# A change to a kernel

A Trainium2 kernel in raw Bass. Each change is traced through the code before it is run; then its result is given, and at the end why.

## The inputs

From the reference program:

~~~python
D_MODEL = 1024
BATCH = 1
SEQ = 512
DEPTH = 1
EPS = 1e-6
NEG = -1e30
A_HEADS = 8
A_KV_HEADS = 2
A_HEAD_DIM = 64
WINDOW = 128
BLOCK = 128
N_BUCKETS = 32
MAX_DISTANCE = 128
B_HEADS = 8
Q_LORA = 384
KV_LORA = 256
NOPE_DIM = 64
ROPE_DIM = 32
V_DIM = 64
ROPE_THETA = 10000.0
A_WIDTH = A_HEADS * A_HEAD_DIM
B_WIDTH = B_HEADS * V_DIM
MIX_WIDTH = A_WIDTH + B_WIDTH
IN_SPLITS = (A_WIDTH, A_KV_HEADS * A_HEAD_DIM, A_KV_HEADS * A_HEAD_DIM, Q_LORA, KV_LORA, ROPE_DIM)
IN_WIDTH = sum(IN_SPLITS)
N_EXPERTS = 16
EXPERT_FF = 1024
CAPACITY_FACTOR = 2
GRID_W = 64
CTX_LEN = 256
N_MIXERS = 2
A_HEADS_2 = 4
A_DK = 128
A_DV = 256
N_DIR = 2
CHUNK = 64
D_FF = 2816
A_PROJ = 2 * A_HEADS_2 * A_DK + A_HEADS_2 * A_DV + D_MODEL + 2 * N_DIR * A_HEADS_2
N_A = sum(1 for i in range(DEPTH) if i % N_MIXERS == 0)
N_B = DEPTH - N_A
_drawn_inputs = setup_inputs
def setup_inputs(seed=0):
    out = dict(first_inputs(seed))
    for name, value in second_inputs(seed + 1).items():
        if name != "x":
            out[name + "_2"] = value
    return out
def setup_inputs(seed=0):
    import zlib
    import numpy as np
    out = dict(_drawn_inputs(seed))
    spreads = {}
    factors = {'a_sink': 8.0,
     'b_mod_2': 3.183,
     'g_mix_2': 3.853,
     'g_ffn_2': 5.35,
     'a_head_gain_2': 8.0,
     'f_b_conv_2': 8.0}
    for name, (base, spread) in spreads.items():
        noise = np.random.default_rng([zlib.crc32(name.encode()), seed]).standard_normal(out[name].shape)
        drawn = base * np.exp(spread * noise) if base else spread * noise
        out[name] = __import__('jax').numpy.asarray(drawn.astype(out[name].dtype))
    for name, factor in factors.items():
        out[name] = (out[name] * factor).astype(out[name].dtype)
    return out
~~~

## The kernel

This version passes the check below. Parts that the changes do not touch are left out, as marked.

~~~python
from contextlib import ExitStack
import math
import numpy as np
import concourse.bass as bass
from concourse import mybir
F32 = mybir.dt.float32
F32R = mybir.dt.float32r
ALU = mybir.AluOpType
ACT = mybir.ActivationFunctionType
AX = mybir.AxisListType
P = 128
S = 512
D = 1024
NT = S // P
KD = D // P
HALF = 512
AH, AKV, AD = 8, 2, 64
CQ, CKV, ROPE, NOPE, VD = 384, 256, 32, 64, 64
BH, BW = 8, 96
# ... lines 20 to 22 left out
NEXP, CAP, PAIRS = 16, 64, 8
# ... lines 24 to 27 left out
CTXN = 256
NCT = CTXN // P
ALLN = CTXN + S
# ... lines 31 to 33 left out
SLOT = 2048
# ... lines 35 to 38 left out
XR = 24576
PERS = 28672
T16 = 33280
Z = 37376
QKV = 43136
SPARE = 51328
WORDS = 53190
SHARED = {
# ... lines 47 to 53 stand in the diff
    "dve_moe": "x_selcur x_onehot x_GT x_xe_d x_xT_d x_gcol x_act x_ye_d x_ylo x_add",
    "pe_mlstm": "pe_kr pe_rg pe_mb pe_Ms pe_St pe_Mo pe_yT pe_w2",
    "pe_ffn": "pe_hF pe_up pe_dn",
    "act_stats": "ssq1 rs1s sqBq sqBk st2s sqA sqG rO2 ssq2 rs2s ssq3 rs3s rsAs rsMs ssq4 rs4s ssq5 rs5s",
# ... lines 58 to 64 stand in the diff
    "pool_mlstm": "vone kp dmm qs yo",
    "pool_ffn": "hl gl_lo",
    "dve_stats": "rs1e rs1 stA stA_e stA_r stC_e stC_r st2r st2e st2i rO1 rO3 rs2e rs2 rs3e rs3 rsAe rsA rsMe rsM rs4e rs4 rs5h rs5e rs5",
    "dve_setup": "csil0 ones cols0 cols cols2 bvec qcols",
# ... lines 69 to 75 stand in the diff
    "pe_ctx": "pe_hcT pe_vc",
    "dve_proj": "xs hT hT_m hcT_m gsel0 gsel plo wg_lo gl gc gabs lf bc cc mm bm Gr Mn cn ql v_d mcol Rb",
# ... lines 78 to 90 left out
    def inc(self, name, key=0, by=1):
        shared = SEM_OF.get(name, name)
        self.count[shared] = self.count.get(shared, 0) + by
        self.here[name, key] = self.count[shared]
        return self.sem(name), by
    def at(self, name, key=0):
        return self.sem(name), self.value(name, key)
# ... lines 98 to 102 left out
def constants():
    ident = np.eye(P, dtype=np.float32)
    slot = np.tile(np.arange(1, CAP + 1, dtype=np.float32), (P, 1))
    slotc = (np.arange(P) % CAP + 1).astype(np.float32)[:, None]
    pos = np.arange(S, dtype=np.float32)
    freqs = (10000.0 ** (-np.arange(0, ROPE, 2, dtype=np.float32) / ROPE)).astype(np.float32)
    ang = (pos[:, None] * freqs[None, :]).astype(np.float32)
# ... lines 110 to 117 left out
    hot[bucket[inside], np.nonzero(inside)[0]] = 1.0
    outside = np.tile(np.where(inside, 0.0, NEG).astype(np.float32), (P, 1))
# ... lines 120 to 126 stand in the diff
    vc_dram = nc.dram_tensor("ctx_values_dram", (P, NCT * HALF), F32, kind="Internal").ap()
    bvec_dram = nc.dram_tensor("bias_rows_dram", (AH, P, S), F32, kind="Internal").ap()
    ctx = ExitStack()
    with ctx:
        M = Marks(nc, ctx, known)
        inc, at = M.inc, M.at
        base = -(-nc.sbuf_base // 32) * 32
        SB = ctx.enter_context(nc.sbuf_tensor("sb", [P, WORDS], F32))
# ... lines 135 to 142 left out
        CONV = place("conv", SPARE, 3 * S, F32)
        PS = ctx.enter_context(nc.psum_tensor("ps", [P, 8 * HALF], F32))
        def sb(off, *shape):
            n = int(np.prod(shape))
            v = SB[:, off:off + n]
            if len(shape) == 2:
                return v.rearrange("p (a b) -> p a b", a=shape[0])
            if len(shape) == 3:
                return v.rearrange("p (a b c) -> p a b c", a=shape[0], b=shape[1])
            return v
        def view(v, *shape):
            return v.rearrange("p (a b) -> p a b", a=shape[0])
        def bank(b, n=HALF):
            return PS[:, b * HALF:b * HALF + n]
# ... lines 157 to 161 left out
        ident, slot_row, slot_col, cosT, sinT = small(P), small(CAP), small(1), small(4, 16), small(4, 16)
        col1, col2 = small(P), small(P)
# ... lines 164 to 170 left out
        ssq, rs = small(16), small(16)
# ... lines 172 to 175 left out
        mc = small(2, 48)
        gs1, gs2, gsc = small(8), small(8), small(8)
        wr = small(KD, 16)
# ... lines 179 to 183 left out
        sm4 = small(8)
        aff = small(NT, 16)
        posT = small(NT, 16)
        tmp64 = small(NT, 16)
        max8 = small(2, 8)
# ... lines 189 to 191 left out
        MODROW = where[0]
        modrow = small(3, HALF)
        vrow = small(2, P)
        csil = small(KD, 32)
# ... lines 196 to 203 left out
        x_res = sb(XR, NT, D)
# ... lines 205 to 213 left out
        bias = sb(QKV + 4096, AH, 384)
# ... lines 215 to 218 left out
        oT_hi = [R_LOW[:, 8192 + k * S:8192 + (k + 1) * S] for k in range(4)] \
            + [place(f"r_oh{k}", o, S, F32R)[:, :] for k, o in enumerate((Z + 4096, Z + 4608, Z + 5120, SPARE))]
# ... lines 221 to 224 left out
        pB = [sb(o, S) for o in (SPARE, SPARE + S, SPARE + 2 * S, Z + 4096)]
# ... lines 226 to 228 left out
        qkT_hi, qkT_lo = ([[place(f"r_{part}{j}{h}", o + 1024 * n + 512 * j, S, F32R)[0:BW, :] for j in range(2)]
                           for h, o in enumerate((Z, Z + 2048, RING + 6 * SLOT, RING + 7 * SLOT))] for n, part in enumerate(("bh", "bl")))
# ... lines 231 to 233 left out
        rO = mxA[:, 0:8]
        h2 = sb(Z, NT, D)
# ... lines 236 to 241 stand in the diff
        SLOT_AT = [RING + SLOT * n for n in range(12)] + [T16, T16 + SLOT]
        RING_AT = SLOT_AT[10:14] + [MODROW, QKV + 6144] + SLOT_AT[0:10]
        ring = [sb(o, 2, D) for o in RING_AT]
        posr = place("r_posr", TABS, S, F32R)[0:16, :]
        selcur = place("r_selcur", SELCUR, P, F32R)[0:16, :]
        h2hi = [place(f"r_h2hi{t}", QKV + t * D, D, F32R) for t in range(NT)]
        h2lo = [place(f"r_h2lo{t}", Z + t * D, D, F32R) for t in range(NT)]
# ... lines 249 to 255 left out
        GT = place("r_gt", SPARE, S, F32R)
        sil = act = sb(SPARE + 512, S)
        onehot = view(place("r_onehot", SPARE + 1024, NT * P, F32R)[:, :], NT)
# ... lines 259 to 263 left out
        krc = sb(SPARE, NCT, MH * MDK)
        xc = [sb(SLOT_AT[6], D), sb(SLOT_AT[6] + D, D)]
        hcT = sb(SLOT_AT[7], KD, CTXN)
# ... lines 267 to 356 left out
        bank_of = {}
        EXPERT_ORDER = [("g", 0), ("u", 0), ("g", 1), ("u", 1), ("y", 0), ("y", 1)]
        @block.tensor
        def _(pe):
            owner = {}
            turn = [0]
            def claim(b, *freed_by):
                for m in owner.get(b, ()):
                    pe.wait_ge(*at(*m))
                owner[b] = freed_by
                return b
            def nb(key, *freed_by, banks=8):
                b = turn[0] % banks
                turn[0] += 1
                bank_of[key] = claim(b, *freed_by)
                return b
# ... lines 373 to 380 left out
            for t in range(NT):
                pe.wait_ge(*at(f"x_in{t}"))
                half, odd = divmod(t, 2)
                for k in range(KD):
# ... lines 385 to 387 left out
                    tr = pe.transpose(bank(b)[:, (k % 2) * 256 + odd * P:(k % 2) * 256 + (odd + 1) * P],
# ... lines 389 to 391 left out
            def keep_busy(b, count):
                for _ in range(count):
                    pe.matmul(bank(b), ident, x_res[:, 0, 0:HALF], start=True, stop=True)
# ... lines 395 to 425 left out
            for j in range(10):
                freed = ("qT_" + "da"[j % 2], j) if j < 4 else ("kz", 3) if j == 4 else ("cT", j - 5)
                b = nb(("T", j), freed)
                for t in range(NT):
# ... lines 430 to 434 left out
                    tr = pe.transpose(bank(b)[:, t * P:(t + 1) * P], src, ident)
# ... lines 436 to 451 left out
            def mod_half(m):
                k, half = divmod(m, 2)
                pe.wait_ge(*at(f"w_mod{m % 5}", m))
                for j2 in range(6):
                    r, j = divmod(6 * half + j2, 4)
                    mm = pe.matmul(PS[32 * j:32 * j + 32, (5 + r) * HALF:(6 + r) * HALF], csil[:, k, :],
                                   w_mod[m % 5][:, j2 * HALF:(j2 + 1) * HALF], start=(k == 0), stop=(k == KD - 1),
                                   skip_group_check=True)
# ... lines 460 to 465 left out
            for b in range(8):
# ... lines 467 to 473 left out
                for i in range(4):
                    x = nb(("At", b, i), ("ptA_" + "da"[i % 2], (b, i)), banks=5)
                    pe.wait_ge(*at("Ap", (b, i)))
                    for kk in range(nk):
                        tr = pe.transpose(bank(x)[:, kk * P:(kk + 1) * P], pA[:, 4 * (b % 2) + i, kk * P:(kk + 1) * P], ident)
# ... lines 479 to 508 left out
            def turn_mod():
                for r in range(3):
                    x = fixed(5 + r, ("mc", r), ("mc", r))
                    pe.wait_ge(*at("modrow", r))
                    for q in range(4):
                        tr = pe.transpose(bank(x)[:, q * P:(q + 1) * P], modrow[:, r, q * P:(q + 1) * P], ident)
# ... lines 515 to 518 left out
            def b_heads(h):
                for j, src in enumerate((qb, kb)):
                    x = fixed(5 + j, ("bT", h, j), (("ql_b", "kl_b")[j], h))
                    for t in range(NT):
                        tr = pe.transpose(PS[0:BW, x * HALF + t * P:x * HALF + (t + 1) * P], src[:, t, h * BW:(h + 1) * BW], ident)
                    tr.then_inc(*inc("pe_bT", (h, j)))
            def first_heads():
# ... lines 526 to 528 left out
                for t in range(NT):
# ... lines 530 to 532 left out
                    for h in range(2):
                        for j, src in enumerate((qb, kb)):
                            x = bank_of["bT", h, j]
                            tr = pe.transpose(PS[0:BW, x * HALF + t * P:x * HALF + (t + 1) * P], src[:, t, h * BW:(h + 1) * BW], ident)
# ... lines 537 to 547 left out
            def b_values(g):
                x = fixed(7, ("Bo", g), ("oTb", g))
                for kk in range(NT):
                    for e in range(2):
# ... lines 552 to 554 left out
                        mm = pe.matmul(PS[64 * e:64 * e + 64, x * HALF:x * HALF + 256], vb[:, kk, h * VD:(h + 1) * VD],
                                       pT[g % 2][e][:, kk, :], start=(kk == 0), stop=(kk == NT - 1), skip_group_check=True)
# ... lines 557 to 569 left out
            for u in range(32):
# ... lines 571 to 574 left out
                for kk in range(NT):
                    tr = pe.transpose(bank(x)[:, kk * P:(kk + 1) * P], pB[u % 4][:, kk * P:(kk + 1) * P], ident)
                tr.then_inc(*inc("pe_Bt", u))
                if u == 24:
                    turn_mod()
                if u % 8 in (0, 3) and u < 24:
                    b_heads(u // 8 * 2 + u % 8 // 3 + 2)
# ... lines 582 to 589 stand in the diff
                        if t == 0 and hf == 0:
                            pe.wait_ge(*at("wol", k))
                            pe.wait_ge(*at("oTl", k))
# ... lines 593 to 602 stand in the diff
                        o = k % 2 * CTXN + tt * P
                        tr = pe.transpose(bank(x)[:, o:o + P], xc[tt][:, k * P:(k + 1) * P], ident)
                    if k % 2:
                        tr.then_inc(*inc("pe_hcT", k // 2))
            def turn_affinities():
                x2 = nb("affT", ("affT", 0), banks=7)
                pe.wait_ge(*at("aff"))
# ... lines 610 to 619 stand in the diff
                        mm = pe.matmul(bank(bank_of["vc", tt]), hcT[:, k, tt * P:(tt + 1) * P], w_vc[:, k, :],
                                       start=(k == 0), stop=(k == KD - 1))
                        if k == KD // 2 - 1 and tt == NCT - 1:
# ... lines 623 to 665 stand in the diff
            tr.then_inc(*inc("pe_posT"))
            def gather(i):
                pe.wait_ge(*at("x_onehot", i))
                for hf in range(2):
                    claim(6 + hf, ("x_xe_" + "da"[hf], i))
                    for t in range(NT):
                        if i == 0:
                            pe.wait_ge(*at("h2hi", t))
                            pe.wait_ge(*at("h2lo", t))
                        for part in (h2hi, h2lo):
                            mm = pe.matmul(bank(6 + hf), onehot[:, t, :], part[t][:, hf * HALF:(hf + 1) * HALF],
                                           start=(t == 0 and part is h2hi), stop=(t == NT - 1 and part is h2lo))
                    mm.then_inc(*inc("x_pe_xe", (i, hf)))
                claim(5, ("x_gcol", i))
                for t in range(NT):
                    mm = pe.matmul(bank(5, 16), onehot[:, t, :].bitcast(F32), aff[:, t, :], start=(t == 0), stop=(t == NT - 1))
                mm.then_inc(*inc("x_pe_g", i))
            def turn_xe(i):
                pe.wait_ge(*at("x_xe_d", i))
                pe.wait_ge(*at("x_xe_a", i))
                for j in range(2):
                    claim(6 + j, ("x_xT_" + "da"[j], i))
                    for q in range(4):
                        tr = pe.transpose(bank(6 + j)[:, q * P:(q + 1) * P], xe[:, 512 * j + q:512 * (j + 1):4], ident)
                    tr.then_inc(*inc("x_pe_xT", (i, j)))
            def turn_act(i, e):
                claim(3, ("x_aT", (i, e)))
                pe.wait_ge(*at("x_act", (i, e)))
                for fb in range(4):
                    tr = pe.transpose(bank(3)[:, fb * P:(fb + 1) * P], act[:, fb:512:4], ident)
# ... lines 696 to 769 left out
            for t in range(NT):
# ... lines 771 to 774 left out
                for k in range(KD):
                    x = nb(("hT", k), ("hT_a" if k in T_ACT else "hT", k)) if t == 0 else bank_of["hT", k]
                    tr = pe.transpose(bank(x)[:, t * P:(t + 1) * P], xn[:, t, k * P:(k + 1) * P], ident)
                    if t == NT - 1:
                        tr.then_inc(*inc("pe_hT", k))
            def first_keys():
# ... lines 781 to 789 left out
                for k in range(KD):
                    pe.wait_ge(*at(("hT_l", "hT_m")[k % 2], k))
                    for h in range(2):
                        mm = pe.matmul(bank(bank_of["kl", h]), w_h[:, k, h * P:(h + 1) * P], hT_lo[k], start=False, stop=(k == KD - 1),
                                       skip_group_check=True)
# ... lines 795 to 814 left out
            def m_turn_keys(h):
                x = nb(("kr", h), ("kr", h))
                pe.wait_ge(*at("kl", h))
                for n in range(NT):
                    tr = pe.transpose(bank(x)[:, n * P:(n + 1) * P], kTm[:, h, n * P:(n + 1) * P], ident)
                tr.then_inc(*inc("pe_kr", h))
            def m_columns():
# ... lines 822 to 825 left out
                for n, rows in enumerate(blocks):
                    tr = pe.transpose(bank(x)[:, n * 36:(n + 1) * 36], rows, ident[0:36, 0:36])
# ... lines 828 to 1051 left out
        def _(eng):
            act_ = nc.scalar.activation
            def copy(o, i_, scale=1.0, bias=0.0):
                return act_(o, i_, ACT.Identity, bias=bias, scale=scale)
            v1 = vrow[:, 0, :]
            eng.wait_ge(*at("vrow0"))
            def rows(dst, r, name, n):
                eng.dma_start(dst[r:r + n, :], I[name].rearrange("a (r c) -> (a r) c", c=P)).then_inc(*inc("vec1_in", "last", 16))
# ... lines 1060 to 1069 left out
            def x_turned(half, ks):
                for k in ks:
                    eng.wait_ge(*at("pe_xT", (half, k | 1)))
                    copy(xT_hi[k][:, half * 256:(half + 1) * 256], bank(4 * half + k // 2)[:, (k % 2) * 256:(k % 2 + 1) * 256],
                         scale=col1[:, C_LN1 + k:C_LN1 + k + 1]).then_inc(*inc("xT_h", (half, k)))
# ... lines 1075 to 1134 left out
            for n in range(4):
                g, e = divmod(n, 2)
                copy(kz[64 * e:64 * e + 64, g, :], bank(bank_of["T", 4])[64 * g:64 * g + 64, :],
                     scale=col2[64 * g:64 * g + 64, C_AK:C_AK + 1]).then_inc(*inc("kz", n))
# ... lines 1139 to 1155 left out
            for b in range(8):
# ... lines 1157 to 1170 left out
                for e in range(2):
                    a = copy(oT[:, 2 * g + e, n * P:(n + 1) * P], bank(bank_of["Ao", b])[:, e * P:(e + 1) * P],
                             scale=col1[:, C_OA + 2 * g + e:C_OA + 2 * g + e + 1])
# ... lines 1174 to 1210 left out
            def b_out(g):
# ... lines 1212 to 1216 left out
                copy(oT[:, 4 + g // 2, g % 2 * 256:(g % 2 + 1) * 256], bank(bank_of["Bo", g], 256),
                     scale=col1[:, C_OB + g // 2:C_OB + g // 2 + 1]).then_inc(*inc("oTb", g))
# ... lines 1219 to 1227 left out
            for r in range(3):
                eng.wait_ge(*at("pe_mod", 15))
# ... lines 1230 to 1251 left out
            for k in range(4, KD):
                wo_round(k)
# ... lines 1254 to 1283 stand in the diff
                        if tt:
                            eng.wait_ge(*at("ssqc", tt - 1))
                        act_(sb(SLOT_AT[7], D), xc[tt], ACT.Square, accum_out=ssq[:, 12 + tt:13 + tt]).then_inc(*inc("ssqc", tt))
                if t == 1:
# ... lines 1288 to 1298 stand in the diff
            def x_rows(i):
# ... lines 1300 to 1304 left out
            def y_rows(i, e):
                eng.wait_ge(*at("x_used", 24 * i + 16 + 4 * e + 3))
                b = 1 + e
                copy(ye[64 * e:64 * e + 64, 0:HALF], PS[0:64, b * HALF:(b + 1) * HALF]).then_inc(*inc("x_ye_a", (i, e)))
# ... lines 1309 to 1536 left out
            for q, (kind, j) in enumerate(PIECES):
# ... lines 1538 to 1541 left out
                for f in (2 * j, 2 * j + 1) if kind == "up" else ():
# ... lines 1543 to 1547 left out
                    copy(conv[:, f % 3, :], bank(bank_of["gate", f]), scale=col2[:, C_CONV + NF + f:C_CONV + NF + f + 1],
                         bias=col2[:, C_BCONV + f:C_BCONV + f + 1]).then_inc(*inc("cv1", f))
# ... lines 1550 to 1567 left out
        def _(eng):
# ... lines 1569 to 1799 left out
            mean_eps(rO[:, 4:8], bank(7, 4), HALF).then_inc(*inc("rO1", 1))
# ... lines 1801 to 1815 stand in the diff
                o = x_res[:, t, hf * HALF:(hf + 1) * HALF]
                if part:
                    eng.wait_ge(*at("x1", (t, 0, hf)))
                eng.wait_ge(*at("pe_wo", (t, part, hf)))
                ve.scalar_tensor_tensor(o, bank(bank_of["wo", t, part, hf]), rO[:, 4 * part + t:4 * part + t + 1], o,
                                        ALU.mult, ALU.add).then_inc(*inc("x1", (t, part, hf)))
# ... lines 1822 to 1824 left out
            for t in range(NT):
                c = slice(4 + t, 5 + t)
                if t == 1:
                    eng.wait_ge(*at("ssqc", NCT - 1))
                    mean_eps(rs[:, 12:14], ssq[:, 12:14], D).then_inc(*inc("rsce"))
                for hf in range(2):
                    x1_add(t, 1, hf)
# ... lines 1832 to 1858 stand in the diff
            ve.reciprocal(sm4[:, 4:8], sm4[:, 4:8]).then_inc(*inc("lgr"))
            eng.wait_ge(*at("lgr"))
            ve.tensor_tensor(aff, tmp64, sm4[:, 4:8].unsqueeze(2).broadcast_to([P, NT, 16]), ALU.mult).then_inc(*inc("aff"))
            h2_rest(3)
            eng.wait_ge(*at("affT"))
            for r in range(CAP // 8):
                if r:
                    eng.wait_ge(*at("topk", 2 * r - 1))
                ve.max(max8[0:16, r % 2, :], work).then_inc(*inc("topk", 2 * r))
                eng.wait_ge(*at("topk", 2 * r))
                ve.match_replace(work, max8[0:16, r % 2, :], work, -1.0).then_inc(*inc("topk", 2 * r + 1))
            eng.wait_ge(*at("topk", 2 * (CAP // 8) - 1))
            ve.tensor_scalar(sel, work, 0.0, None, ALU.is_lt).then_inc(*inc("sel"))
            eng.wait_ge(*at("sel"))
            ve.tensor_tensor_scan(scan16, ones[0:16, 0:1].broadcast_to([16, S]), sel, 0.0, ALU.mult, ALU.add).then_inc(*inc("slots"))
            eng.wait_ge(*at("slots"))
            ve.tensor_tensor(posr, scan16, sel, ALU.mult).then_inc(*inc("pos"))
            eng.wait_ge(*at("pe_posT"))
            ve.tensor_copy(posT, bank(bank_of["posT"], 64).rearrange("p (t e) -> p t e", t=NT)).then_inc(*inc("posT"))
            eng.wait_ge(*at("posT"))
            def choose(i):
# ... lines 1880 to 1882 left out
                for e in range(2):
                    a = ve.tensor_tensor(onehot[:, :, e * CAP:(e + 1) * CAP],
                                         posT[:, :, 2 * i + e:2 * i + e + 1].broadcast_to([P, NT, CAP]),
# ... lines 1886 to 2014 left out
                ve.tensor_tensor_scan(TM, CC, CC, 0.0, ALU.max, ALU.max).then_inc(*inc("mm"))
# ... lines 2016 to 2221 left out
            for q, (kind, j) in enumerate(PIECES):
# ... lines 2223 to 2235 left out
                if (kind, j) in (("down", 2), ("down", 5)):
# ... lines 2237 to 2239 left out
                    for t in range(NT):
                        for hf in range(2):
                            eng.wait_ge(*at("pe_dn", (j, t, hf)))
                            gated_add(bank(bank_of["dn", group, t, hf]), 1, t, hf, "x3", (group, t, hf)).then_inc(*inc("x3", (group, t, hf)))
                            if group and hf == 0:
                                o = x_res[:, t, 0:HALF]
                                eng.wait_ge(*at("ssq5", (t, 0)))
                                mean_eps(rs[:, 8 + t:9 + t], ssq[:, 8 + t:9 + t], D).then_inc(*inc("rs5h", t))
                                ve.tensor_tensor(o, o, gfin[:, 0:HALF], ALU.mult).then_inc(*inc("xg", t))
                        if group:
                            c, o = slice(8 + t, 9 + t), x_res[:, t, HALF:D]
                            eng.wait_ge(*at("rs5h", t))
                            eng.wait_ge(*at("ssq5", (t, 1)))
                            ve.scalar_tensor_tensor(rs[:, c], ssq[:, 12 + t:13 + t], 1.0 / D, rs[:, c], ALU.mult, ALU.add).then_inc(*inc("rs5e", t))
                            eng.wait_ge(*at("rs5s", t))
                            ve.reciprocal(rs[:, c], rs[:, c]).then_inc(*inc("rs5", t))
                            eng.wait_ge(*at("rs5", t))
                            ve.scalar_tensor_tensor(o, o, rs[:, c], gfin[:, HALF:D], ALU.mult, ALU.mult).then_inc(*inc("fin", t))
        @block.gpsimd
        def _(eng):
            eng.memset(vrow.rearrange("p a b -> p (a b)"), 1.0).then_inc(*inc("vrow0"))
            eng.wait_ge(*at("vrow0"))
            v2 = vrow[:, 1, :]
            def rows(dst, r, name, n):
                eng.dma_start(dst[r:r + n, :], I[name].rearrange("a (r c) -> (a r) c", c=P)).then_inc(*inc("vec_in", "last", 16))
# ... lines 2265 to 2270 stand in the diff
            eng.dma_start(v2[C_BQN:C_BQN + 1, 0:64], I["b_qn_g"]).then_inc(*inc("vec_in", "last", 16))
            eng.dma_start(v2[C_BKN:C_BKN + 1, 0:64], I["b_kn_g"]).then_inc(*inc("vec_in", "last", 16))
            for q in range(4):
                eng.dma_start(v2[C_BG:C_BG + 1, 32 * q:32 * q + 4], I["a_b_gate_2"][:, 4 * q:4 * q + 4]).then_inc(*inc("vec_in", "last", 16))
# ... lines 2275 to 2280 stand in the diff
            for r, j4, i in GATE_AT:
                row = modrow[32 * j4:32 * j4 + 1, r, :]
                a = eng.tensor_tensor(row, row, bmrow[32 * j4:32 * j4 + 1, r - 1, :], ALU.add)
            a.then_inc(*inc("gate_row"))
            eng.wait_ge(*at("hcT", KD - 1))
            eng.dma_start(hc_dram, hcT.rearrange("p k q -> p (k q)")).then_inc(*inc("hc_out", 0, 16))
# ... lines 2287 to 2290 left out
            eng.tensor_tensor(p_lo(0), p_raw(0), p_hi(0).bitcast(F32), ALU.subtract).then_inc(*inc("plo0"))
            for k in range(0, KD, 2):
                eng.wait_ge(*at("hT_h", k))
                eng.tensor_tensor(hT_lo[k], hT_x[k], hT_hi[k].bitcast(F32), ALU.subtract).then_inc(*inc("hT_l", k))
            for k in range(0, KD, 2):
                eng.wait_ge(*at("hcT_h", k))
                eng.tensor_tensor(hcT_lo[k], hcT_x[k], hcT_hi[k].bitcast(F32), ALU.subtract).then_inc(*inc("hcT_l", k))
# ... lines 2298 to 2301 left out
            def m_scaled_keys(h):
                if h >= 2:
                    eng.wait_ge(*at("pe_St", (h - 2, 1, 3)))
                for d in range(2):
                    eng.tensor_tensor(kp[h % 2][:, d, 0:NCT, :], krc[:, :, h * MDK:(h + 1) * MDK],
                                      acol[:, 0:NCT, d, h:h + 1].broadcast_to([P, NCT, MDK]), ALU.mult)
                    eng.tensor_tensor(kp[h % 2][:, d, NCT:5, :], kr[:, h, d:d + 3, :],
                                      acol[:, NCT + d:5 + d, d, h:h + 1].broadcast_to([P, 3, MDK]), ALU.mult).then_inc(*inc("kp", (h, d)))
# ... lines 2310 to 2336 left out
            for a in range(2):
                cols = slice(256 * a, 256 * a + 256)
                for k in range(0, KD, 2):
                    eng.wait_ge(*at("hh", (a, k)))
                    eng.tensor_tensor(hF_lo[k][:, cols], hF_x[k][:, cols], hF_hi[k][:, cols].bitcast(F32), ALU.subtract).then_inc(*inc("hl", (a, k)))
            for f in range(NF):
                eng.wait_ge(*at("gh", f))
                eng.tensor_tensor(g_lo(f), conv[:, f % 3, :], g_hi(f).bitcast(F32), ALU.subtract).then_inc(*inc("gl_lo", f))
        @block.sync
        def _(sp):
            sp.dma_start(SB[:, PERS:PERS + P + CAP + 1 + 128], I["const_a"]).then_inc(*inc("const_in", 0, 16))
            xv = I["x"].rearrange("a (t p) d -> p (a t) d", p=P)
            for t in range(NT):
                sp.dma_start(x_res[:, t, :], xv[:, t, :]).then_inc(*inc(f"x_in{t}", 0, 16))
# ... lines 2351 to 2358 left out
            sp.dma_start(bias, bass.AP(bvec_dram.tensor, P - 1, [[S - 1, P], [P * S, AH], [1, 384]])).then_inc(*inc("bias_in", 0, 16))
            wm = I["w_mod_2"].rearrange("a (k p) n -> p (a k) n", p=P)
            sp.wait_ge(*at("pe_z", (3, 2)))
            for m in range(16):
                if m == 14:
                    sp.dma_start(w_qb, I["w_qb"].rearrange("a (k p) n -> p (a k) n", p=P)).then_inc(*inc("w_qb", 0, 16))
                    sp.dma_start(w_kvb, I["w_kvb"].rearrange("a (k p) n -> p (a k) n", p=P)).then_inc(*inc("w_kvb", 0, 16))
                    sp.dma_start(wr, I["w_router"].rearrange("a (k p) n -> p (a k) n", p=P)).then_inc(*inc("wr_in", 0, 16))
                if m >= 5:
                    sp.wait_ge(*at("pe_mod", m - 5))
                sp.dma_start(w_mod[m % 5], wm[:, m // 2, (m % 2) * 3072:(m % 2 + 1) * 3072]).then_inc(*inc(f"w_mod{m % 5}", m, 16))
# ... lines 2370 to 2385 stand in the diff
            sp.dma_start(g2row, I["ln2_g"].broadcast_to([P, D])).then_inc(*inc("g2_in", 0, 16))
# ... lines 2387 to 2407 stand in the diff
            expert_load(6)
            sp.wait_ge(*at("hc_out"))
            sp.wait_ge(*at("vc_out"))
            expert_load(12)
            for c in range(RINGN, NCHUNK, 2):
                expert_load(c)
# ... lines 2414 to 2480 left out
~~~

## The check

Each version is built for the chip and then run in the instruction-level simulator with its race detector on. The run must end, and the outputs must be finite and agree with the reference within bounds. A version can fail by a data race, a semaphore race, a deadlock, NaN or inf, wrong values, a read of memory that it has not written, or a refusal by the build. The simulator fills memory that was never written with NaN and refuses most reads of bytes that still belong to an earlier tile.

## Change 1, to the kernel above

~~~diff
--- before.py
+++ after.py
@@ -47,7 +47,7 @@
     "pe_front": "pe_ln1 pe_vec pe_bvec pe_vec2 pe_xT pe_z pe_T",
     "pe_window": "pe_As pe_At pe_Ao pe_mod",
     "pe_latent": "pe_qb pe_kv pe_mc pe_bT pe_Bs pe_Bt pe_Bo pe_on",
-    "pe_route": "pe_wo pe_h2T pe_lg pe_affT pe_posT",
+    "pe_route": "pe_wo pe_h2T pe_lp pe_lg pe_affT pe_posT",
     "pe_proj": "pe_hT pe_pgl pe_pgc pe_gl pe_gc pe_kl pe_kc pe_ql pe_v pe_mcol pe_o",
     "pe_moe": "x_pe_posb x_pe_g x_pe_xe x_pe_xT x_pe_aT x_pe_sc x_used",
     "act_moe": "x_sil x_aT x_xe_a x_xT_a x_ye_a x_yhi",
@@ -58,7 +58,7 @@
     "act_front": "warm csil xT_h wi_h z_a zsqA zsqC stA_s stC_s zc qT_a kz",
     "act_window": "Ae Aes ptA_a oTa modrow",
     "act_latent": "woh oTh qb_a kv_a kr_ready qh kh Be ptB oTb",
-    "act_router": "h2T_a h2hi lge affT",
+    "act_router": "h2T_a lpe h2hi lge affT",
     "act_proj": "xn_a hT_a gpl gpc hT_h hcT_h phi wg_hi gexp gln kl kc v_a kr acol floor osig",
     "act_mlstm": "cnh gb bb D C0 yf ym yn_a yT_h w2hi",
     "act_ffn": "cv1 cs gh whi hh fin_a",
@@ -69,7 +69,7 @@
     "dve_front": "xT_l wi_l z_d zqk qT_d cT",
     "dve_window": "As negA esA0 Aden Arec Ap ptA_d sumA",
     "dve_latent": "wol oTl qb_d kv_d kr0 krr_t krr qkn qrr_t qk mc gcols sumG ql_b kl_b negB Brec Bp",
-    "dve_router": "x1 rs2h h2 h2T_d h2lo lgx lgm lgs lgr aff topk sel slots pos posT",
+    "dve_router": "lsel x1 rs2h h2 h2T_d h2lo lgw lgx lgm lgs lgr aff topk sel slots pos posT",
     "pool_proj": "plo0 hT_l hcT_l g0",
     "dve_ctx": "rsce rsc",
     "act_ctx": "ssqc rscs xc hcT vc",
@@ -120,7 +120,7 @@
     return np.ascontiguousarray(np.concatenate([ident, slot, slotc, *rot], axis=1)), \
         np.ascontiguousarray(np.concatenate([hot, outside], axis=1))
 C_LN1, C_CQ, C_CKV, C_OA, C_OB, C_GMIX, C_GFFN, C_BMOD, C_C, C_CC = 0, 8, 11, 13, 17, 21, 29, 37, 85, 93
-C_CONV, C_BCONV, C_HG, C_AQ, C_AK, C_BQN, C_BKN, C_BG = 0, 66, 88, 96, 97, 98, 99, 100
+C_CONV, C_BCONV, C_HG, C_AQ, C_AK, C_BQN, C_BKN, C_BG, C_LN2 = 0, 66, 88, 96, 97, 98, 99, 100, 101
 def program(nc, I, out, known):
     gate_dram = nc.dram_tensor("gate_rows_dram", (2, D), F32, kind="Internal").ap()
     hc_dram = nc.dram_tensor("ctx_cols_dram", (P, KD * CTXN), F32, kind="Internal").ap()
@@ -236,6 +236,9 @@
         h2T = sb(QKV + 4096, 2, KD, P)
         g2row = sb(QKV + 6144, D)
         junk2 = sb(SPARE + 512, D)
+        lpart = [sb(SPARE + 1536 + P * i, P) for i in range(2)]
+        lsel = max8.rearrange("p a b -> p (a b)")
+        wr_g = csil
         rows16 = sb(Z + 4096, 2, S)
         scan16, work = rows16[0:16, 0, :], rows16[0:16, 1, :]
         sel = sb(SPARE, S)[0:16, :]
@@ -582,8 +585,8 @@
                 if u % 4 == 1 and u > 4:
                     b_values(u // 4 - 1)
             b_values(7)
-            def out_product(t, part):
-                for hf in range(2):
+            def out_product(t, part, hfs=(0, 1)):
+                for hf in hfs:
                     x = nb(("wo", t, part, hf), ("x1", (t, part, hf)), banks=7)
                     tok, col = slice(t * P, (t + 1) * P), slice(hf * HALF, (hf + 1) * HALF)
                     for k in range(4 * part, 4 * part + 4):
@@ -593,10 +596,10 @@
                         mm = split_product(bank(x), oT_hi[k][:, tok], oT_lo[k][:, tok], wo_hi[:, k, col], wo_lo[:, k, col],
                                            k == 4 * part, k == 4 * part + 3)
                     mm.then_inc(*inc("pe_wo", (t, part, hf)))
-            def turn_context():
+            def turn_context(ks):
                 for tt in range(NCT):
                     pe.wait_ge(*at("xc", tt))
-                for k in range(KD):
+                for k in ks:
                     if k % 2 == 0:
                         x = nb(("hcT", k // 2), ("hcT", k + 1), banks=7)
                     for tt in range(NCT):
@@ -610,10 +613,10 @@
                 for t in range(NT):
                     tr = pe.transpose(PS[0:16, x2 * HALF + t * P:x2 * HALF + (t + 1) * P], aff[:, t, :], ident)
                 tr.then_inc(*inc("pe_affT"))
-            def context_values(ks):
+            def context_values():
                 pe.wait_ge(*at("w_vc"))
-                pe.wait_ge(*at("hcT", KD - 1))
-                for k in ks:
+                for k in range(KD):
+                    pe.wait_ge(*at("hcT", k))
                     for tt in range(NCT):
                         if k == 0:
                             nb(("vc", tt), ("vc", tt), banks=7)
@@ -623,43 +626,57 @@
                             mm.then_inc(*inc("pe_vc", "half"))
                         if k == KD - 1:
                             mm.then_inc(*inc("pe_vc", tt))
-                        if k == 1 and tt == 0:
-                            turn_affinities()
-            def turn_h2(t):
-                for kh in range(2):
-                    x = nb(("h2T", t, kh), ("h2T_" + "da"[kh], t), banks=7)
-                    pe.wait_ge(*at("h2", (t, kh)))
+            def turn_rows(t, khs=(0, 1)):
+                for kh in khs:
+                    x = nb(("h2T", t, kh), ("h2T_" + "ad"[kh], t), banks=7)
+                    pe.wait_ge(*at("x1", (t, 1, kh)))
                     for k in range(4):
-                        tr = pe.transpose(bank(x)[:, k * P:(k + 1) * P], h2[:, t, (4 * kh + k) * P:(4 * kh + k + 1) * P], ident)
+                        tr = pe.transpose(bank(x)[:, k * P:(k + 1) * P], x_res[:, t, (4 * kh + k) * P:(4 * kh + k + 1) * P], ident)
                     tr.then_inc(*inc("pe_h2T", (t, kh)))
-            def logits(t):
+            def logit_parts(t):
                 pe.wait_ge(*at("h2T_d", t))
                 pe.wait_ge(*at("h2T_a", t))
+                o = nb(("lp", t), ("lpe", t), banks=7) * HALF
                 for k in range(KD):
-                    mm = pe.matmul(PS[:, 7 * HALF + 16 * t:7 * HALF + 16 * (t + 1)], h2T[:, t % 2, k, :], wr[:, k, :],
-                                   start=(k == 0), stop=(k == KD - 1))
-                mm.then_inc(*inc("pe_lg", t))
-            pe.wait_ge(*at("wr_in"))
+                    j = k % 4
+                    mm = pe.matmul(PS[32 * j:32 * j + 32, o:o + P], wr_g[:, k, :], h2T[:, t % 2, k, :],
+                                   start=(k < 4), stop=(k >= 4), skip_group_check=True)
+                mm.then_inc(*inc("pe_lp", t))
+            def logit_sums(t):
+                pe.wait_ge(*at("lpe", t))
+                o = 7 * HALF + 16 * t
+                pe.matmul(PS[:, o:o + 16], lpart[t % 2], lsel, start=True, stop=True).then_inc(*inc("pe_lg", t))
+            pe.wait_ge(*at("wr_g"))
             for t in range(NT):
                 out_product(t, 0)
                 if t == 0:
                     out_squares(1)
-            claim(7, ("lgm", 0))
-            for t in range(NT):
-                if t == NT - 1:
-                    turn_context()
-                out_product(t, 1)
-                if t:
-                    turn_h2(t - 1)
-                if t > 1:
-                    logits(t - 2)
-            context_values(range(1))
-            turn_h2(3)
-            logits(2)
-            logits(3)
-            context_values(range(1, KD))
+            claim(7, ("lgw", 0))
+            pe.wait_ge(*at("lsel"))
+            out_product(0, 1)
+            out_product(1, 1)
+            turn_rows(0)
+            out_product(2, 1)
+            turn_rows(1)
+            logit_parts(0)
+            out_product(3, 1, (0,))
+            turn_rows(2)
+            logit_parts(1)
+            logit_sums(0)
+            out_product(3, 1, (1,))
+            logit_parts(2)
+            logit_sums(1)
+            turn_rows(3)
+            logit_sums(2)
+            turn_context(range(4))
+            logit_parts(3)
+            turn_context((4, 5))
+            logit_sums(3)
+            turn_context((6, 7))
+            turn_affinities()
+            context_values()
             x = nb("posT", ("posT", 0), banks=7)
-            keep_busy(x, 1)
+            keep_busy(x, 3)
             pe.wait_ge(*at("pos"))
             for t in range(NT):
                 tr = pe.transpose(bank(x)[:, t * 16:(t + 1) * 16], posr.bitcast(F32)[:, t * P:(t + 1) * P], ident[0:16, 0:16])
@@ -1254,30 +1271,46 @@
                 o_round(k)
             eng.wait_ge(*at("rO1", 1))
             act_(rO, rO, ACT.Sqrt).then_inc(*inc("rO2"))
-            def h2_evac(t):
-                eng.wait_ge(*at("pe_h2T", (t, 1)))
+            def rows_evac(t):
+                eng.wait_ge(*at("pe_h2T", (t, 0)))
+                if t >= 2:
+                    eng.wait_ge(*at("pe_lp", t - 2))
+                copy(h2T[:, t % 2, 0:4, :], bank(bank_of["h2T", t, 0]).rearrange("p (k q) -> p k q", k=4)).then_inc(*inc("h2T_a", t))
+            def parts_evac(t):
+                eng.wait_ge(*at("pe_lp", t))
                 if t >= 2:
                     eng.wait_ge(*at("pe_lg", t - 2))
-                copy(h2T[:, t % 2, 4:8, :], bank(bank_of["h2T", t, 1]).rearrange("p (k q) -> p k q", k=4)).then_inc(*inc("h2T_a", t))
+                copy(lpart[t % 2], bank(bank_of["lp", t], P)).then_inc(*inc("lpe", t))
+            def h2_round(t):
+                eng.wait_ge(*at("h2", (t, 1)))
                 copy(h2hi[t][:, :], h2[:, t, :]).then_inc(*inc("h2hi", t))
+            def context_cols(ks):
+                for k in ks:
+                    eng.wait_ge(*at("pe_hcT", k // 2))
+                    o = k % 2 * CTXN
+                    act_(hcT[:, k, :], bank(bank_of["hcT", k // 2])[:, o:o + CTXN], ACT.Identity, scale=gsc[:, k:k + 1],
+                         bias=mc[:, 1, k:k + 1]).then_inc(*inc("hcT", k))
             for t in range(NT):
-                if t == NT - 1:
-                    for k in range(KD):
-                        eng.wait_ge(*at("pe_hcT", k // 2))
-                        o = k % 2 * CTXN
-                        act_(hcT[:, k, :], bank(bank_of["hcT", k // 2])[:, o:o + CTXN], ACT.Identity, scale=gsc[:, k:k + 1],
-                             bias=mc[:, 1, k:k + 1]).then_inc(*inc("hcT", k))
                 if t == 1:
                     eng.wait_ge(*at("rsce"))
                     act_(rs[:, 12:14], rs[:, 12:14], ACT.Sqrt).then_inc(*inc("rscs"))
                 for hf in range(2):
+                    if t == NT - 1 and hf:
+                        rows_evac(2)
+                        parts_evac(1)
+                        h2_round(2)
+                        parts_evac(2)
                     eng.wait_ge(*at("x1", (t, 1, hf)))
                     act_(junk2[:, hf * HALF:(hf + 1) * HALF], x_res[:, t, hf * HALF:(hf + 1) * HALF], ACT.Square,
                          accum_out=ssq[:, 4 + 2 * t + hf:5 + 2 * t + hf]).then_inc(*inc("ssq2", (t, hf)))
+                if t:
+                    rows_evac((0, 1, 3)[t - 1])
                 eng.wait_ge(*at("rs2e", t))
                 act_(rs[:, 4 + t:5 + t], rs[:, 4 + t:5 + t], ACT.Sqrt).then_inc(*inc("rs2s", t))
-                if t:
-                    h2_evac(t - 1)
+                if t > 1:
+                    parts_evac((0, 3)[t - 2])
+                if t in (1, 2):
+                    h2_round(t - 1)
                 if t == 0:
                     eng.wait_ge(*at("xc_in"))
                     for tt in range(NCT):
@@ -1288,11 +1321,12 @@
                     eng.wait_ge(*at("rsc"))
                     for tt in range(NCT):
                         copy(xc[tt], xc[tt], scale=rs[:, 12 + tt:13 + tt]).then_inc(*inc("xc", tt))
-            h2_evac(3)
             eng.wait_ge(*at("lgm"))
             act_(tmp64, tmp64, ACT.Exp).then_inc(*inc("lge"))
+            h2_round(3)
             eng.wait_ge(*at("pe_affT"))
             copy(work, PS[0:16, bank_of["affT"] * HALF:(bank_of["affT"] + 1) * HALF]).then_inc(*inc("affT"))
+            context_cols(range(KD))
             for tt in range(NCT):
                 eng.wait_ge(*at("pe_vc", tt))
                 copy(vc[:, tt, :], bank(bank_of["vc", tt])).then_inc(*inc("vc", tt))
@@ -1801,15 +1835,15 @@
             eng.wait_ge(*at("rO2"))
             ve.reciprocal(rO, rO).then_inc(*inc("rO3"))
             eng.wait_ge(*at("rO3"))
+            ve.tensor_reduce(lsel, ident.rearrange("p (j c) -> p c j", j=4)[:, 0:16, :], AX.X, ALU.add).then_inc(*inc("lsel"))
             eng.wait_ge(*at("x_again"))
             eng.wait_ge(*at("g2_in"))
-            def h2_evac(t):
-                eng.wait_ge(*at("pe_h2T", (t, 0)))
+            def rows_evac(t):
+                eng.wait_ge(*at("pe_h2T", (t, 1)))
                 if t >= 2:
-                    eng.wait_ge(*at("pe_lg", t - 2))
-                ve.tensor_copy(h2T[:, t % 2, 0:4, :], bank(bank_of["h2T", t, 0]).rearrange("p (k q) -> p k q", k=4)).then_inc(*inc("h2T_d", t))
+                    eng.wait_ge(*at("pe_lp", t - 2))
+                ve.tensor_copy(h2T[:, t % 2, 4:8, :], bank(bank_of["h2T", t, 1]).rearrange("p (k q) -> p k q", k=4)).then_inc(*inc("h2T_d", t))
             def h2_rest(t):
-                eng.wait_ge(*at("pe_h2T", (t, 1)))
                 eng.wait_ge(*at("h2hi", t))
                 ve.tensor_tensor(h2lo[t][:, :], h2[:, t, :], h2hi[t][:, :].bitcast(F32), ALU.subtract).then_inc(*inc("h2lo", t))
             def x1_add(t, part, hf):
@@ -1832,27 +1866,34 @@
                     if hf == 0:
                         eng.wait_ge(*at("ssq2", (t, 0)))
                         mean_eps(rs[:, c], ssq[:, 4 + 2 * t:5 + 2 * t], D).then_inc(*inc("rs2h", t))
+                        if t == NT - 1:
+                            rows_evac(2)
+                            h2_rest(2)
+                if t in (1, 2):
+                    rows_evac(t - 1)
                 if t == 1:
                     eng.wait_ge(*at("rscs"))
                     ve.reciprocal(rs[:, 12:14], rs[:, 12:14]).then_inc(*inc("rsc"))
                 eng.wait_ge(*at("rs2h", t))
                 eng.wait_ge(*at("ssq2", (t, 1)))
                 ve.scalar_tensor_tensor(rs[:, c], ssq[:, 5 + 2 * t:6 + 2 * t], 1.0 / D, rs[:, c], ALU.mult, ALU.add).then_inc(*inc("rs2e", t))
+                if t == NT - 1:
+                    rows_evac(3)
                 eng.wait_ge(*at("rs2s", t))
                 ve.reciprocal(rs[:, c], rs[:, c]).then_inc(*inc("rs2", t))
                 eng.wait_ge(*at("rs2", t))
                 for hf in range(2):
                     s_ = slice(hf * HALF, (hf + 1) * HALF)
                     ve.scalar_tensor_tensor(h2[:, t, s_], x_res[:, t, s_], rs[:, c], g2row[:, s_], ALU.mult, ALU.mult).then_inc(*inc("h2", (t, hf)))
-                if t:
-                    h2_evac(t - 1)
+                if t in (1, 2):
                     h2_rest(t - 1)
-            h2_evac(3)
             eng.wait_ge(*at("pe_lg", 3))
             lgt = bank(7, 64).rearrange("p (t e) -> p t e", t=NT)
-            ve.tensor_reduce(sm4[:, 0:4], lgt, AX.X, ALU.max).then_inc(*inc("lgx"))
+            ve.tensor_tensor(tmp64, lgt, rs[:, 4:8].unsqueeze(2).broadcast_to([P, NT, 16]), ALU.mult).then_inc(*inc("lgw"))
+            eng.wait_ge(*at("lgw"))
+            ve.tensor_reduce(sm4[:, 0:4], tmp64, AX.X, ALU.max).then_inc(*inc("lgx"))
             eng.wait_ge(*at("lgx"))
-            ve.tensor_tensor(tmp64, lgt, sm4[:, 0:4].unsqueeze(2).broadcast_to([P, NT, 16]), ALU.subtract).then_inc(*inc("lgm"))
+            ve.tensor_tensor(tmp64, tmp64, sm4[:, 0:4].unsqueeze(2).broadcast_to([P, NT, 16]), ALU.subtract).then_inc(*inc("lgm"))
             eng.wait_ge(*at("lge"))
             ve.tensor_reduce(sm4[:, 4:8], tmp64, AX.X, ALU.add).then_inc(*inc("lgs"))
             eng.wait_ge(*at("lgs"))
@@ -2265,6 +2306,7 @@
             eng.dma_start(v2[C_CONV:C_CONV + 66, :], I["f_w_conv_2"].rearrange("a k (r c) -> (a k r) c", c=P)).then_inc(*inc("vec_in", "last", 16))
             rows(v2, C_BCONV, "f_b_conv_2", NF)
             rows(v2, C_HG, "a_head_gain_2", 8)
+            rows(v2, C_LN2, "ln2_g", 8)
             for r, name in ((C_AQ, "a_q_norm_g"), (C_AK, "a_k_norm_g")):
                 for e in range(2):
                     eng.dma_start(v2[r:r + 1, 64 * e:64 * e + 64], I[name]).then_inc(*inc("vec_in", "last", 16))
@@ -2275,6 +2317,11 @@
             eng.dma_start(gq.rearrange("p a b -> p (a b)"), I["b_qr_g"].broadcast_to([P, ROPE])).then_inc(*inc("rope_in", 0, 16))
             eng.dma_start(gk.rearrange("p a b -> p (a b)"), I["b_kr_g"].broadcast_to([P, ROPE])).then_inc(*inc("rope_in", 0, 16))
             eng.dma_start(sink, I["a_sink"].broadcast_to([P, AH])).then_inc(*inc("rope_in", 0, 16))
+            eng.wait_ge(*at("wr_in"))
+            eng.wait_ge(*at("cols2"))
+            eng.wait_ge(*at("pe_mod", 15))
+            eng.tensor_tensor(wr_g[:, :, 0:16], wr, col2[:, C_LN2:C_LN2 + 8].unsqueeze(2).broadcast_to([P, KD, 16]), ALU.mult).then_inc(*inc("wr_g"))
+            eng.wait_ge(*at("wr_g"))
             eng.wait_ge(*at("modrow", 2))
             eng.wait_ge(*at("pe_mc", 2))
             eng.wait_ge(*at("bmod_in"))
@@ -2370,16 +2417,16 @@
             sp.wait_ge(*at("pe_mod", 14))
             sp.dma_start(w_o, I["w_o"].rearrange("a (k p) n -> p (a k) n", p=P)).then_inc(*inc("w_o", 0, 16))
             experts = [I[n].rearrange("a e (c p j) f -> (a e) c p (j f)", p=P, j=4) for n in ("w_gate", "w_up", "w_down")]
-            def expert_load(c):
+            def expert_load(c, halves=None):
                 kind, e = EXPERT_ORDER[c % 24 // 4]
                 s = c % RINGN
                 rows = experts["guy".index(kind)][c // 24 * 2 + e, c % 4 // 2]
                 if c >= RINGN:
                     sp.wait_ge(*at("x_used", c + 1 - RINGN))
-                if RING_AT[s + 1] == RING_AT[s] + SLOT:
+                if halves is None and RING_AT[s + 1] == RING_AT[s] + SLOT:
                     sp.dma_start(sb(RING_AT[s], 2 * SLOT), rows).then_inc(*inc(f"w_slot{s // 2}", c, 16))
                 else:
-                    for i in range(2):
+                    for i in halves or (0, 1):
                         sp.dma_start(sb(RING_AT[s + i], SLOT), rows[:, i * SLOT:(i + 1) * SLOT]).then_inc(*inc(f"w_slot{s // 2}", c, 16))
             sp.wait_ge(*at("pe_Bo", 7))
             sp.dma_start(x_res, xv).then_inc(*inc("x_again", 0, 16))
@@ -2387,21 +2434,25 @@
             for r, j4, i in GATE_AT:
                 sp.dma_start(bmrow[32 * j4:32 * j4 + 1, r - 1, :], I["b_mod_2"][:, (4 * r + j4) * HALF:(4 * r + j4 + 1) * HALF]).then_inc(*inc("bmod_in", 0, 16))
             sp.wait_ge(*at("pe_on", 1))
+            expert_load(10, (1,))
             for t in range(NCT):
                 sp.dma_start(xc[t], I["ctx_2"][0, t * P:(t + 1) * P, :]).then_inc(*inc("xc_in", 0, 16))
             aw = I["a_w_in_2"].rearrange("a (k p) n -> p (a k) n", p=P)
             sp.wait_ge(*at("pe_wo", (3, 0, 1)))
             sp.dma_start(w_vc, aw[:, :, 1024:1024 + HALF]).then_inc(*inc("w_vc", 0, 16))
             sp.dma_start(wg, I["a_w_in_2"].rearrange("a (k p) n -> p (a k) n", p=P)[:, :, 3072:3088]).then_inc(*inc("wg_in", 0, 16))
-            for c in (14, 10):
-                expert_load(c)
+            expert_load(14)
+            expert_load(10, (0,))
+            expert_load(2, (0,))
             sp.wait_ge(*at("gate_row"))
             for r, j4, i in GATE_AT:
                 sp.dma_start(gate_dram[i // 2:i // 2 + 1, (i % 2) * HALF:(i % 2 + 1) * HALF], modrow[32 * j4:32 * j4 + 1, r, :]).then_inc(*inc("gate_out", 0, 16))
             sp.wait_ge(*at("pe_wo", (3, 1, 1)))
-            for c in (0, 2, 8):
-                expert_load(c)
+            expert_load(0)
+            expert_load(2, (1,))
+            expert_load(8)
             sp.wait_ge(*at("gate_out"))
+            sp.wait_ge(*at("pe_lp", NT - 1))
             sp.wait_ge(*at("h2", (NT - 1, 1)))
             expert_load(4)
             sp.wait_ge(*at("pe_vc", NCT - 1))
~~~

### Trace

1. Hunks in order.
- SHARED: `pe_lp`, `lpe`, `lsel`, `lgw` join the PE, ACT and DVE groups; `wr_g` appears in no printed group.
- `C_LN2 = 101`, 8 rows of `v2`.
- New views: `lpart` at `SPARE+1536`, 2×128 words; `lsel` over `max8`; `wr_g` over `csil`.
- PE: `out_product`/`turn_context` split; `turn_rows` transposes `x_res`; `logit_parts` (column tiles); `logit_sums` into bank 7; new order; `keep_busy(x, 3)`.
- ACT: `rows_evac`, `parts_evac`, `h2_round`, `context_cols` moved after `affT`.
- DVE: `lsel` reduce, `rows_evac`, `h2_rest` loses its `pe_h2T` wait, `lgw` multiply.
- Pool: `ln2_g` rows, `wr_g` product.
- SP: half loads of chunks 10 and 2, wait on `pe_lp` 3.

2. Values. Old logit: (x·rs·g)·W. New: `wr_g = wr * col2[:, 101+k]`, so partition p, block k carries g[128k+p]; rows 101..108 fit in 128. Part j sums k=j and j+4 into partitions 32j..32j+31. `lsel[p,c] = sum_j ident[p,32j+c]` is 1 where p%32==c<16, so `logit_sums` adds the four parts. `lgw` multiplies by `rs[:,4:8]`, all reciprocals done after `wait rs2, 3`. The algebra agrees. Columns 16:32 of `wr_g` keep `csil` data, written earlier since `mod_half` reads `csil[:, k, :]` whole; they get multiplied by zero and stay finite.

3. Accumulation flags. `start=(k < 4)` goes to quadrant k, k=4..7 accumulate there. The Trainium skill, PSUM — Partial Sum Buffer, states that a first matmul clears bits only on the quadrants it writes, so the four groups are independent. `logit_sums` uses start and stop together on disjoint columns 16t of bank 7; data of earlier t stays. DVE reads bank 7 after `pe_lg` 3; `rO1` read of bank 7 precedes `x1` part 1, which PE waits on in `turn_rows(0)`.

4. Banks, relative (nb numbers mod 7). Part 0 takes 8, then: wo(0,1,0/1)=n0,n1; wo(1,1)=n2,n3; h2T(0)=n4,n5; wo(2,1)=n6,n7; h2T(1)=n8,n9; lp0=n10; wo(3,1,0)=n11; h2T(2)=n12,n13; lp1=n14; wo(3,1,1)=n15; lp2=n16; h2T(3)=n17,n18; hcT0,1=n19,n20; lp3=n21; hcT2=n22; hcT3=n23; affT=n24; vc0,1=n25,n26; posT=n27.
Each claim waits on the owner seven back. n11 needs `h2T_a` 0, n12 `h2T_d` 0, n15 `h2T_a` 1, n16 `h2T_d` 1, n17 `lpe` 0, n19 `h2T_a` 2, n20 `h2T_d` 2, n21 `lpe` 1, n22 `x1` (3,1,1), n23 `lpe` 2, n24 `h2T_a` 3, n25 `h2T_d` 3, n26 `hcT` 1, n27 `hcT` 3.

5. Deadlock around the context columns? ACT runs `context_cols` only after the `affT` copy, which needs `pe_affT`. PE's path to `turn_affinities` (n19–n24) waits on no `hcT` mark; the first is `wait hcT, k` in `context_values`, after it. No cycle there.

6. Deadlock in the main loop.
ACT order: t0 ssq2, rs2s0, ssqc; t1 rscs, ssq2, rows_evac(0), rs2s1, h2_round(0), xc; t2 ssq2, rows_evac(1), rs2s2, parts_evac(0), h2_round(1); t3 ssq2(3,0), rows_evac(2), parts_evac(1), h2_round(2), parts_evac(2), ssq2(3,1), rows_evac(3), rs2s3, parts_evac(3).
- t2: `parts_evac(0)` needs `pe_lp` 0, which needs `h2T_d` 0 (DVE t1) and `pe_h2T` 1 (needs `x1` (1,1,·)). Both arrive.
- t3: DVE does x1(3,1,0), `rows_evac(2)` (needs `pe_h2T` (2,1), issued after wo(3,1,0) and before wo(3,1,1)), `h2_rest(2)` needing `h2hi` 2. ACT reaches `h2_round(2)` after `parts_evac(1)`, needing `pe_lp` 1, which needs `h2T_d` 1 and `h2T_a` 1 from t2. Available.
- `parts_evac(2)` waits `pe_lp` 2, which follows wo(3,1,1); that claim needs only `h2T_a` 1. `logit_parts(2)` needs `h2T_d` 2, done before x1(3,1,1). It resolves.
- DVE `rs2e` 3 then `rows_evac(3)` needs `pe_h2T` (3,1), after `x1` (3,1,1); `logit_sums(1)` ahead of it needs `lpe` 1. ACT `rows_evac(3)` then `rs2s` 3. `parts_evac(3)` needs `pe_lp` 3 ← `h2T_d` 3, `xc` from t1. `pe_lg` 3 follows; `lgm`, `lge`, `h2_round(3)` (`h2` (3,1) done before `lgw`). Every wait is reachable.

7. Double buffers. `h2T[t%2]` rewrite waits `pe_lp` t-2; `lpart[t%2]` rewrite waits `pe_lg` t-2; reads wait `h2T_*` and `lpe`. `lsel` is overwritten by `ve.max(max8…)` after DVE's `wait pe_lg, 3`. `h2lo` overwrites `h2` in place; PE no longer reads `h2`, and `h2hi` t is still waited, so the dropped wait guarded nothing left. `tmp64` chain has `lgw`, `lgx`, `lgm` waits.

8. `lpart` placement. WORDS−SPARE = 53190−51328 = 1862; 1536+256 = 1792 fits. `junk2` and `onehot` end at SPARE+1536, `oT_hi[7]` at SPARE+512, `pB` at SPARE+1536. Other users of SPARE+1536 are in lines left out.

9. `wr_g` over `csil`. Pool waits `pe_mod` 15, `cols2`, `wr_in`, and PE waits `wr_g`. `wr_in` is issued at m==14, independent of later PE work. An unlisted name takes its own semaphore through `SEM_OF.get(name, name)`. The adjacent pool wait `wr_g` precedes the next op.

10. Early loads. RING_AT has 16 entries: s0..3 = SLOT10, 11, 12 (T16), 13; s4 MODROW; s5 QKV+6144; s6..15 = SLOT0..9.
- `expert_load(10,(1,))` writes s11 = SLOT5 after `pe_on` 1; `(0,)` writes SLOT4 at the old place. `xc` at SLOT6 is loaded after the same wait. What occupies SLOT5 then is placed in lines left out; `qkT` uses SLOT6,7.
- `expert_load(2,(0,))` writes T16 = 33280 after `pe_wo` (3,0,1). `oT_hi[0:4]` is `R_LOW[:, 8192…]`, base not printed; `oT`, `oT_lo` also unseen. If T16 holds the part-0 halves, the wait covers them; the part-1 half stays after `pe_wo` (3,1,1).
- Semaphores: `w_slot5` and `w_slot1` now reach 32 under key c; `here[name,key]` holds the last count, so a reader waits the full 32 rather than an intermediate value.

11. Chunk 4 half 1 writes QKV+6144..8192; `h2T` spans QKV+4096..6144 and `g2row` 6144..7168. `h2` (3,1) covers `g2row`; MODROW..+2048 covers `modrow` 1536, `vrow` 256, `csil` 256, hence `wr_g`, covered by the new `wait pe_lp, 3`. `h2hi` at QKV..QKV+4096 does not meet `h2T`.

12. The moved `hcT` write at SLOT7: ACT's junk write there (`ssqc`) is ordered through `rsce`→`xc`→`pe_hcT`. Chunk 12 (SLOT6,7) waits `hc_out`, which follows `hcT` 7. PE `context_values` writes vc banks while ACT reads hcT banks; vc1 (n26) takes the bank of hcT0 (n19), and by step 4 its claim needs `hcT` 1. ACT `h2_round(3)` and `Exp` touch disjoint memory. `keep_busy` reads `x_res` tile 0 as a pure reader.

13. Weighing. No printed line shows a fault. The riskiest printed access is chunk 4 landing on `wr_g`, closed by `sp.wait_ge(*at("pe_lp", NT - 1))`. The early loads into SLOT5 and T16 rest on unprinted placements and would show as a data race if wrong. A pass is expected.

Verdict before the run: it passes the check (chance of passing: 70 in 100).

### Result

The version passed the check. It also gave the right result on a Trainium2 chip.

## Why change 1 passed

A near version failed with a data race:

~~~text
PsumBankConflict: PSUM bank conflict (core 0): PE WRITE(ps) and the earlier Activation READ(ps) both use PSUM bank 7, partitions 0-31, and nothing orders them: the earlier instruction is Activation instruction #328 and engine PE is only synchronized with Activation instructions through #326.
Prior Instruction I-8231 : ACT Activation wait:S[pe_route]>=19 out=[dt.float32@sb_set+52864:[[53190, 128], [1, 128]]] in=[dt.float32@ps_set+3584:[[4096, 128], [1, 128]], 0, 1, 0] func=ActivationFunctionType.Identity  update:S[act_router]++1
[cut]
~~~

From that version to this one:

~~~diff
--- before.py
+++ after.py
@@ -637,7 +637,5 @@
                 pe.wait_ge(*at("h2T_d", t))
                 pe.wait_ge(*at("h2T_a", t))
-                if t >= 2:
-                    pe.wait_ge(*at("lpe", t - 2))
-                o = 7 * HALF + t % 2 * P
+                o = nb(("lp", t), ("lpe", t), banks=7) * HALF
                 for k in range(KD):
                     j = k % 4
@@ -647,5 +645,5 @@
             def logit_sums(t):
                 pe.wait_ge(*at("lpe", t))
-                o = 7 * HALF + 256 + 16 * t
+                o = 7 * HALF + 16 * t
                 pe.matmul(PS[:, o:o + 16], lpart[t % 2], lsel, start=True, stop=True).then_inc(*inc("pe_lg", t))
             pe.wait_ge(*at("wr_g"))
@@ -1283,6 +1281,5 @@
                 if t >= 2:
                     eng.wait_ge(*at("pe_lg", t - 2))
-                o = t % 2 * P
-                copy(lpart[t % 2], bank(7)[:, o:o + P]).then_inc(*inc("lpe", t))
+                copy(lpart[t % 2], bank(bank_of["lp", t], P)).then_inc(*inc("lpe", t))
             def h2_round(t):
                 eng.wait_ge(*at("h2", (t, 1)))
@@ -1892,5 +1889,5 @@
                     h2_rest(t - 1)
             eng.wait_ge(*at("pe_lg", 3))
-            lgt = bank(7)[:, 256:320].rearrange("p (t e) -> p t e", t=NT)
+            lgt = bank(7, 64).rearrange("p (t e) -> p t e", t=NT)
             ve.tensor_tensor(tmp64, lgt, rs[:, 4:8].unsqueeze(2).broadcast_to([P, NT, 16]), ALU.mult).then_inc(*inc("lgw"))
             eng.wait_ge(*at("lgw"))
~~~

The easiest place to break is the PSUM bank that holds the logit parts. The Trainium skill, PSUM — Partial Sum Buffer, states that two engines collide on one bank and 32-partition quadrant even at different columns, so PSUM is guarded by bank, not by address.

The near version put the parts at `7 * HALF + t % 2 * P` and the sums at `7 * HALF + 256 + 16 * t`, all in bank 7. The message's prior instruction I-8231 reads 128 columns at `ps_set+3584` (7×512) into `sb_set+52864` (51328+1536, `lpart[0]`), so it is `parts_evac` for an even t. The PE write is not named. It is likely `logit_parts(1)`, which waits only on `h2T_d` 1 and `h2T_a` 1 and skips `lpe` for t<2. In ACT's order `h2T_a` 1, `rs2s` 2, `parts_evac(0)` the copy lies two instructions later, which fits #326 and #328.

This version has `o = nb(("lp", t), ("lpe", t), banks=7) * HALF`. The parts go to banks 0 to 6, and the bank's next claim waits on `lpe` t. From `claim(7, ("lgw", 0))` until the logits are read, bank 7 then takes only `logit_sums` writes, and DVE reads it after `eng.wait_ge(*at("pe_lg", 3))`. ACT no longer reads the parts from bank 7. The chip run also gave the right result.

The trace in hindsight. Steps 3 and 4 decided it: the `lp` tiles take rotating banks n10, n14, n16, n21, whose later claims wait on `lpe`, and bank 7 is read only after `pe_lg` 3. The trace never named a bank shared across columns as the risk; step 13 ranked chunk 4 over `wr_g` first. Steps 2, 8, 9 and 10 rested on left-out lines: the finite `csil` columns 16:32, other users of SPARE+1536, the semaphore of `wr_g`, and the occupants of SLOT5 and T16. The passing run, race-free and with finite, correct outputs, settles those doubts for the schedule checked.

To carry over. When a change adds a PSUM intermediate that one engine evacuates while PE keeps writing, check the ordering per bank and quadrant, not per column range: each PE write into that bank and quadrant must be ordered after the last ACT or DVE read of it before that write, as here by a wait on that read's mark.
